# A change to a kernel

A Trainium2 kernel in Tile. Each change is traced through the code before it is run; then its result is given, and at the end why.

## The inputs

From the reference program:

~~~python
D_MODEL = 1024
BATCH = 1
SEQ = 256
DEPTH = 1
CHUNK = 64
D_CONV = D_MODEL
CONV_WIDTH = 31
D_SGU = D_MODEL
SGU_BLOCK = 128
SGU_GROUPS = 8
SGU_GROUP_DIM = D_SGU // SGU_GROUPS
D_IN = 2 * D_CONV + 2 * D_SGU + 2 * D_MODEL
SPLITS = (D_CONV, 2 * D_CONV, 2 * D_CONV + 2 * D_SGU, 2 * D_CONV + 2 * D_SGU + D_MODEL)
N_EXPERTS = 32
TOP_K = 4
D_EXPERT = D_MODEL
SWIGLU_LIMIT = 7.0
SWIGLU_ALPHA = 1.702
MOE_BLOCK = 128
LN_EPS = 1e-5
DEEPNORM_ALPHA = float((2 * DEPTH) ** 0.25)
DEEPNORM_BETA = float((8 * DEPTH) ** -0.25)
RET_WIDTH = D_MODEL
RET_HEADS = 8
RET_HEAD_DIM = RET_WIDTH // RET_HEADS
RET_CHUNK = 128
ROPE_BASE = 10000.0
LRU_WIDTH = D_MODEL
LRU_BLOCKS = 8
LRU_BLOCK_DIM = LRU_WIDTH // LRU_BLOCKS
LRU_C = 8.0
CONV_WIDTH_2 = 4
MIX_WIDTH = RET_WIDTH + LRU_WIDTH
IN_SPLITS = (RET_WIDTH, 2 * RET_WIDTH, 3 * RET_WIDTH, 4 * RET_WIDTH, 4 * RET_WIDTH + LRU_WIDTH)
IN_WIDTH = 4 * RET_WIDTH + 2 * LRU_WIDTH
NORM_EPS = 1e-6
DEPTH_3 = 2
N_MIXERS = 2
def setup_inputs(seed=0):
    out = dict(first_inputs(seed))
    for name, value in second_inputs(seed + 1).items():
        if name != "x":
            out[name + "_2"] = value
    for name, value in third_inputs(seed + 2).items():
        if name != "x":
            out[name + "_3"] = value
    return out
def setup_inputs(seed=0):
    import zlib
    import numpy as np
    out = dict(_drawn_inputs(seed))
    spreads = {}
    factors = {'b_in': 6.262,
     'conv_b': 8.0,
     'ln_a_g': 7.749,
     'ln_a_b': 8.0,
     'b_a': 8.0,
     'ln_v_g': 8.0,
     'ln_v_b': 8.0,
     'b_s': 4.489,
     'b_b': 8.0,
     'b_out': 3.607,
     'b_router': 7.708,
     'b_gu': 5.667,
     'b_dn': 8.0,
     'conv_b_2': 2.85,
     'gate_a_b_2': 33.825,
     'gate_x_b_2': 8.0,
     'gla_norm_3': 5.39,
     'gla_head_gain_3': 37.019,
     's5_norm_3': 48.888,
     's5_lam_re_3': 64.0,
     's5_lam_im_3': 32.232,
     's5_log_dt_3': 32.832,
     's5_b_re_3': 45.808,
     's5_b_im_3': 45.088,
     's5_c_re_3': 44.368,
     's5_c_im_3': 45.592,
     's5_b_glu_3': 59.282,
     'final_norm_3': 30.79}
    for name, (base, spread) in spreads.items():
        noise = np.random.default_rng([zlib.crc32(name.encode()), seed]).standard_normal(out[name].shape)
        drawn = base * np.exp(spread * noise) if base else spread * noise
        out[name] = __import__('jax').numpy.asarray(drawn.astype(out[name].dtype))
    for name, factor in factors.items():
        out[name] = (out[name] * factor).astype(out[name].dtype)
    return out
~~~

## The kernel

This version passes the check below. Parts that the changes do not touch are left out, as marked.

~~~python
import math
from contextlib import ExitStack
import numpy as np
import concourse.bass as bass
import concourse.tile as tile
from concourse import mybir
from concourse.masks import make_identity
F32 = mybir.dt.float32
F32R = mybir.dt.float32r
BF16 = mybir.dt.bfloat16
I32 = mybir.dt.int32
U32 = mybir.dt.uint32
# ... lines 13 to 17 left out
P = 128
T = 256
D = 1024
NE = 32
# ... lines 22 to 28 left out
ORDER += [_q[_c].pop(0) for _c in "ccba" * 5 + "cba" * 2 + "bccc"]
# ... lines 30 to 45 left out
class Stream:
    def __init__(self, K, ctx, name, plan, nw, nh, side, wp=None):
        self.K, self.plan, self.nw, self.ahead = K, plan, nw, nh - 1
        self.wp = wp or ctx.enter_context(K.tc.tile_pool(name=f"wp_{name}", bufs=nw, side=side, reuse_waits="tile"))
        self.hl = ctx.enter_context(K.tc.tile_pool(name=f"hl_{name}", bufs=nh, side=side, reuse_waits="tile"))
        self.tiles, self.used = [], 0
# ... lines 52 to 55 left out
    def extend(self, ctx, n, side):
        pool = ctx.enter_context(self.K.tc.tile_pool(name="wp_more", bufs=n, side=side, reuse_waits="tile"))
        self.more = pool, n, len(self.tiles)
        self.nw += n
    def pool(self):
        if self.more is not None:
# ... lines 62 to 64 left out
        return self.wp
    def load(self, most=1 << 20):
        K, plan = self.K, self.plan
        while len(self.tiles) < min(len(plan), most) and len(self.tiles) < self.used + self.nw:
            ent = plan[len(self.tiles)]
            t = self.pool().tile([P, 4, 512], F32, tag="w", name="wt")
# ... lines 71 to 79 left out
            self.tiles.append(t)
# ... lines 81 to 89 left out
    def split(self, into=None):
# ... lines 91 to 103 left out
        if into is None:
# ... lines 105 to 108 left out
        with K.tc.issue_after(K.hi_after) if K.hi_after is not None else ExitStack():
            nc.scalar.activation(hi, w[:, k0:k0 + 2], AF.Copy)
        e = K.lo_engine()
        with K.tc.issue_after(K.lo_after[e is nc.gpsimd]) if K.lo_after is not None else ExitStack():
            e.tensor_sub(lo, w[:, k0:k0 + 2], hi.bitcast(F32))
        self.parts.append((hi, lo))
# ... lines 115 to 122 left out
    def step(self):
        while len(self.parts) <= self.ahead and self.split():
            pass
        return self.parts.pop(0)
class Kern:
    def __init__(self, tc, I, out):
        self.tc, self.nc, self.I, self.out = tc, tc.nc, I, out
# ... lines 130 to 150 left out
    def background(self, gen, n):
        item = [gen, n, 0]
        self.bg.append(item)
        return item
    def setup(self, ctx):
        tc, nc, I = self.tc, self.nc, self.I
        self.cst = ctx.enter_context(tc.tile_pool(name="cst", bufs=1))
        self.sm = ctx.enter_context(tc.tile_pool(name="sm", bufs=2))
        self.dr = ctx.enter_context(tc.tile_pool(name="dr", bufs=1, space=DRAM))
        self.pd = ctx.enter_context(tc.tile_pool(name="pd", bufs=4, space=PSUM))
        self.px = ctx.enter_context(tc.tile_pool(name="px", bufs=4, space=PSUM))
# ... lines 162 to 174 left out
    def V(self, name, i=None):
        o, n = PV[name]
        if i is None:
            return self.pv[:, o:o + n]
        return self.pv[:, o + i:o + i + 1]
    def act_pool(self, ctx, name, bufs, nb4, side):
        self.ap = ctx.enter_context(self.tc.tile_pool(name=f"ap_{name}", bufs=4, side=side, reuse_waits="tile"))
# ... lines 182 to 185 left out
    def stream(self, ctx, name, plan, nw, nh, side, wp=None):
        self.ws = Stream(self, ctx, name, plan, nw, nh, side, wp)
# ... lines 188 to 235 left out
    def rstd(self, var, eps, scale=None, n=1, r=None):
        nc = self.nc
        if r is None:
# ... lines 239 to 241 left out
        if scale is None:
# ... lines 243 to 245 left out
        if r is None:
# ... lines 247 to 284 left out
    def bcast(self, src_row, n=D, name="bc", tag=None, pool=None, eng=None, bufs=None):
        if pool is None:
# ... lines 287 to 296 left out
    def to_T_part(self, xn, xh, xl, g, ka, kb):
        nc = self.nc
        for k in range(ka, kb, 2):
# ... lines 300 to 303 left out
            for q in range(2):
                kk = k + q
                oh, ol = xh[:, kk], xl[:, kk]
                gg = g(kk) if g is not None else 1.0
                nc.scalar.activation(oh, ps[:, q], AF.Copy, scale=gg)
                if g is None:
                    nc.vector.tensor_sub(ol, ps[:, q], oh.bitcast(F32))
                else:
                    nc.vector.scalar_tensor_tensor(ol, ps[:, q], gg, oh.bitcast(F32), op0=ALU.mult, op1=ALU.subtract)
# ... lines 313 to 316 left out
    def block1(self, ctx):
        nc, I = self.nc, self.I
# ... lines 319 to 329 left out
        for e in dense(wi, 6, 7, 4, 5, 8, 9, 10, 11):
            plan += [e, rest.pop(0)]
        plan += dense(I["w_b"], 0, 1) + dense(I["w_a"], 0, 1) + dense(I["w_out"], 0, 1)
        self.stream(ctx, "block1", plan, 9, 3, "left", self.wp)
# ... lines 334 to 377 left out
        def mod_unit(r, k, w):
# ... lines 379 to 383 left out
            if k == 7:
# ... lines 385 to 387 left out
                m2 = self.modT2.rearrange("p (g q) -> p g q", q=4)
                if r == 1:
                    nc.vector.tensor_copy(m2[:, 0:2], src[:, 2:4])
                else:
                    nc.vector.tensor_scalar(m2[:, 2:4], src[:, 0:2], 1.0, None, op0=ALU.add)
# ... lines 393 to 597 left out
        nc, I, rt = self.nc, self.I, self.rt
# ... lines 599 to 603 left out
        self.w1 = rt.tile([P, 8, NE], F32, name="w1")
# ... lines 605 to 646 left out
        r = self.rstd(mv[:, 1:2], LN_EPS, r=rt.tile([P, 1], F32, name=f"r1{t}"))
        self.s1[t] = mv, r
        if t == 0:
            nc.gpsimd.tensor_mul(nb, nb, r)
            o = x[:, t, hs[1]]
            nc.scalar.activation(o, rr[:, t, hs[1]], AF.Identity, scale=r, bias=nb)
            nc.gpsimd.tensor_mul(o, o, p1g[:, hs[1]])
            nc.gpsimd.tensor_add(o, o, p1b[:, hs[1]])
        for h in vec:
            nc.vector.scalar_tensor_tensor(x[:, t, hs[h]], rr[:, t, hs[h]], mv[:, 0:1], p1g[:, hs[h]],
                                           op0=ALU.subtract, op1=ALU.mult)
        for h in vec:
            nc.vector.scalar_tensor_tensor(x[:, t, hs[h]], x[:, t, hs[h]], r, p1b[:, hs[h]], op0=ALU.mult, op1=ALU.add)
        def stats(t):
            s2 = self.sm.tile([P, 2, 6], F32, tag="bst2", name="bst2")
            for h in range(2):
                nc.vector.bn_stats(s2[:, h], x[:, t, hs[h]])
            mv = rt.tile([P, 2], F32, name=f"mv2{t}")
            self.last_stats = nc.vector.bn_aggr(mv, s2.rearrange("p a b -> p (a b)"))
            self.s2[t] = mv, self.rstd(mv[:, 1:2], LN_EPS, r=rt.tile([P, 1], F32, name=f"r2{t}"))
        if t:
            with self.tc.issue_after(aggr.ins):
                stats(0)
            stats(1)
    def keep_warm(self, n, ins=None):
        with self.tc.issue_after(ins) if ins is not None else ExitStack():
            pw = self.pd.tile([P, P], F32, tag="pd", name="warm")
            for _ in range(n):
                self.nc.tensor.matmul(pw, self.ident, self.ident, start=True, stop=True)
    def logits(self, rrT):
        nc, rt = self.nc, self.rt
        pl = self.px.tile([P, 2, P], F32, tag="px", name="pl")
        for t in range(2):
            for h in range(2):
                for j in range(4):
                    k = 4 * h + j
                    nc.tensor.matmul(pl[32 * j:32 * j + 32, t], self.w1[:, k], rrT[:, k, t * P:(t + 1) * P],
                                     start=h == 0, stop=h == 1)
        part = self.ap.tile([P, 2, P], F32, tag="tv", name="part")
        lg = self.lg = rt.tile([P, 2, NE], F32, name="lg")
        p2 = self.px.tile([P, 2, NE], F32, tag="px", name="pl2")
        for t in range(2):
            nc.scalar.activation(part[:, t], pl[:, t], AF.Copy)
            mm = nc.tensor.matmul(p2[:, t], part[:, t], self.id4, start=True, stop=True)
        self.keep_warm(28, mm.ins)
        tm = rt.tile([P, 2, NE], F32, name="ltm")
        for t in range(2):
            m1, r1 = self.s1[t]
            o = lg[:, t]
            co = rt.tile([P, 1], F32, name=f"co{t}")
            nc.gpsimd.tensor_mul(co, m1[:, 0:1], r1)
            nc.gpsimd.tensor_scalar(tm[:, t], self.rc[:, 0], co, None, op0=ALU.mult)
            nc.gpsimd.tensor_sub(tm[:, t], self.rc[:, 1], tm[:, t])
            nc.scalar.activation(o, p2[:, t], AF.Copy, scale=r1)
            nc.gpsimd.tensor_add(o, o, tm[:, t])
        for t in range(2):
            m2, r2 = self.s2[t]
            o = lg[:, t]
            nc.vector.scalar_tensor_tensor(o, self.rc[:, 2], m2[:, 0:1], o, op0=ALU.mult, op1=ALU.add)
            nc.vector.scalar_tensor_tensor(o, o, r2, self.rc[:, 3], op0=ALU.mult, op1=ALU.add)
    def ln_pair(self, src, st, dst=None):
        nc = self.nc
        dst = src if dst is None else dst
        mv = self.sm.tile([P, 2, 2], F32, tag="bmv2", name="bmv2")
        for t in range(2):
            nc.vector.bn_aggr(mv[:, t], st[t].rearrange("p a b -> p (a b)"))
        r = self.rstd(mv[:, :, 1], LN_EPS, n=2)
        nm = self.sm.tile([P, 1], F32, tag="nmr", name="nmr")
        nc.vector.scalar_tensor_tensor(nm, mv[:, 1, 0:1], -1.0, r[:, 1:2], op0=ALU.mult, op1=ALU.mult)
        nc.scalar.activation(dst[:, 1], src[:, 1], AF.Identity, scale=r[:, 1:2], bias=nm)
        nc.vector.tensor_scalar(dst[:, 0], src[:, 0], mv[:, 0, 0:1], r[:, 0:1], op0=ALU.subtract, op1=ALU.mult)
    def moe(self, ctx):
        tc, nc, I = self.tc, self.nc, self.I
        yp = ctx.enter_context(tc.tile_pool(name="moey", bufs=1, side="right", reuse_waits="tile"))
        y = yp.tile([P, 2, D], F32, name="y")
        bg = y[0:NE].rearrange("p t n -> p (t n)")
        nc.sync.dma_start(bg, I["b_gu"])
        mp = ctx.enter_context(tc.tile_pool(name="moe", bufs=1, side="right", reuse_waits="tile"))
        m2 = ctx.enter_context(tc.tile_pool(name="moe2", bufs=2, side="right", reuse_waits="tile"))
        ml = ctx.enter_context(tc.tile_pool(name="moel", bufs=1, side="left", reuse_waits="tile"))
# ... lines 727 to 733 stand in the diff
        sh2 = lambda k: self.modT2[:, k:k + 1]
# ... lines 735 to 743 stand in the diff
            for q in range(parts):
                nc.sync.dma_start(w[:, :, q * m:(q + 1) * m], ap[:, :, q * m:(q + 1) * m])
            return w
        def weights(src, p0=None, p1=None):
            gu, dn = src(I["w_gu"]), src(I["w_dn"])
            return [unit(gu[k:k + 1].rearrange("a p n -> p a n"), 2048, p0) for k in range(8)], \
                lambda: [unit(dn[k], 1024, p1, 2 if p1 and k == 3 else 1) for k in range(4)]
        tg0, dn0 = weights(lambda a: a[0])
        h2 = mp.tile([P, 2, D], F32, name="h2")
        for t in range(2):
            mv, r = self.s2[t]
            nb = self.sm.tile([P, 1], F32, tag="nmr", name="nmr")
            nc.gpsimd.tensor_mul(nb, mv[:, 0:1], r)
            nc.gpsimd.tensor_scalar(nb, nb, -1.0, None, op0=ALU.mult)
            nc.scalar.activation(h2[:, t], x1[:, t], AF.Identity, scale=r, bias=nb)
        def transposed(t):
            o = m2.tile([P, 8, P], F32, tag="xg", name="h2T")
            for k0 in range(0, 8, 4):
                ps = self.px.tile([P, 4, P], F32, tag="px", name="tp")
                for q in range(4):
                    nc.tensor.transpose(ps[:, q], h2[:, t, (k0 + q) * P:(k0 + q + 1) * P], self.ident)
                for q in range(4):
                    modulate(o[:, k0 + q], ps[:, q], k0 + q, k0)
            return o
        def modulate(o, i, k, dve):
            if dve:
                nc.vector.tensor_scalar(o, i, sc2(k), sh2(k), op0=ALU.mult, op1=ALU.add)
            else:
                nc.scalar.activation(o, i, AF.Identity, scale=sc2(k), bias=sh2(k))
        bgu = mp.tile([3 * NE, 2 * E1], BF16, name="bgu")
        iot, icol, tri, keyb, capr, lg = self.iot, self.icol, self.tri, self.keyb, self.capr, self.lg
        ex = mp.tile([P, 2, 4], F32, name="ex")
        nm = mp.tile([P, 2], F32, name="nm")
        sme = mp.tile([P, 2], F32, name="sme")
        for t in range(2):
# ... lines 779 to 790 stand in the diff
        nc.tensor.matmul(pp[:, 1], tri, A[:, 1], start=False, stop=True)
        nc.vector.scalar_tensor_tensor(PW[:, 0], pp, 1.0, A, op0=ALU.add, op1=ALU.mult)
# ... lines 793 to 799 stand in the diff
            n = 4
            for k0 in range(0, 8, n):
                pg = self.px.tile([P, n, M], F32, tag="px", name="pg")
                for k in range(n):
                    for t in range(2):
                        nc.tensor.matmul(pg[:, k], h2[:, t, (k0 + k) * P:(k0 + k + 1) * P], oh[:, t, :M],
                                         start=t == 0, stop=t == 1)
                for k in range(n):
# ... lines 808 to 814 stand in the diff
                                        op0=ALU.is_equal, op1=ALU.mult)
            pt = self.px.tile([P, 2, P], F32, tag="px", name="pcw")
            for t in range(2):
                nc.tensor.transpose(pt[:, t], cw[:, t], self.ident)
            cT = m2.tile([P, 2, P], F32, tag="cT", name="cT")
            nc.scalar.activation(cT, pt, AF.Copy)
            return cT
        def cls(r):
            for r0, r1, cp in CLASSES:
                if r0 <= r < r1:
                    return P // cp
        pc = self.px.tile([NE, NE + 1], F32, tag="px", name="pc")
        for t in range(2):
            nc.tensor.matmul(pc[:, 0:NE], self.ones[:, 0:NE], A[:, t], start=t == 0, stop=t == 1)
        for t in range(2):
            mm = nc.tensor.matmul(pc[:, NE:], A[:, t], self.ones[:, 0:1], start=t == 0, stop=t == 1)
        self.keep_warm(6, mm.ins)
        cnt = mp.tile([NE, NE + 1], F32, name="cnt")
        nc.vector.tensor_copy(cnt, pc)
        key = mp.tile([NE, NE + 1], F32, name="key")
        nc.vector.scalar_tensor_tensor(key, cnt, 64.0, keyb, op0=ALU.mult, op1=ALU.add)
        gt = mp.tile([NE, NE], F32, name="gt")
        rank = mp.tile([NE, 1], F32, name="rank")
        nc.vector.tensor_scalar(gt, key[:, 0:NE], key[:, NE:], None, op0=ALU.is_gt)
        nc.vector.tensor_reduce(rank, gt, axis=AX.X, op=ALU.add)
        R = mp.tile([NE, NE], F32, name="R")
        nc.vector.tensor_scalar(R, iot[:NE, :NE], rank, None, op0=ALU.is_equal)
        R3 = mp.tile([3 * NE, NE], BF16, name="R3")
        for i in range(3):
            nc.gpsimd.tensor_copy(R3[NE * i:NE * i + NE], R)
        pr = self.px.tile([1, 2, NE], F32, tag="px", name="pr")
        nc.tensor.matmul(pr[:, 0], icol[:NE], R, start=True, stop=True)
        nc.tensor.matmul(pr[:, 1], cnt[:, NE:], R, start=True, stop=True)
        ids = mp.tile([1, NE], I32, name="ids")
        got_ids = nc.vector.tensor_copy(ids, pr[:, 0])
        xg = gather(PW[:, 0, :, 0:1], cls(0))
        with tc.issue_after(got_ids.ins):
            nc.vector.tensor_scalar(nm, mx[:, :, 0], -1.0, None, op0=ALU.mult)
            for t in range(2):
                nc.scalar.activation(ex[:, t], mx[:, t, 0:4], AF.Exp, bias=nm[:, t:t + 1], accum_out=sme[:, t:t + 1])
            nc.vector.reciprocal(sme, sme)
            nc.vector.tensor_mul(ex, ex, sme[:, :, None].to_broadcast([P, 2, 4]))
            nc.vector.tensor_mul(oh4, oh4, ex[:, :, :, None].to_broadcast([P, 2, 4, NE]))
            nc.vector.tensor_reduce(PW[:, 1], oh4.rearrange("p t k e -> p t e k"), axis=AX.X, op=ALU.add)
        ovf = mp.tile([1, NE], F32, name="ovf")
        nc.vector.tensor_sub(ovf, pr[:, 1], capr)
        nc.vector.tensor_scalar(ovf, ovf, 0.0, None, op0=ALU.is_gt)
        ovm = mp.tile([1, 1], F32, name="ovm")
        nc.vector.tensor_reduce(ovm, ovf, axis=AX.X, op=ALU.add)
        self.ovi = mp.tile([1, 1], I32, name="ovi")
        nc.vector.tensor_copy(self.ovi, ovm)
        PWT = mp.tile([NE, 2, 2, P], F32, name="PWT")
        pt = self.px.tile([NE, 2, 2, P], F32, tag="px", name="pawt")
        for i in range(2):
            for t in range(2):
                nc.tensor.transpose(pt[:, i, t], PW[:, i, t], self.ident)
        nc.scalar.activation(PWT, pt, AF.Copy)
        ps = self.px.tile([P, 2, 2, NE], F32, tag="px", name="paws")
        for i in range(2):
            for t in range(2):
                nc.tensor.matmul(ps[:, i, t], PWT[:, i, t], R, start=True, stop=True)
        S = mp.tile([P, 2, 2, NE], F32, name="S")
        nc.vector.tensor_copy(S, ps)
        pos, WS = S[:, 0], S[:, 1]
        def bias_down(bdn):
            for t in range(2):
                for n in range(2):
                    pb = self.px.tile([P, 512], F32, tag="px", name="pb")
                    nc.tensor.matmul(pb, PWT[:, 1, t], bdn[:, n * 512:(n + 1) * 512], start=True, stop=True)
                    yo = y[:, t, n * 512:(n + 1) * 512]
                    nc.vector.tensor_add(yo, yo, pb)
        def gate_up(r, J, xg, tg, ahead=None):
            M, Wd = P // J, E1 // J
            npt = max(1, 4 // J)
            ps = [self.pd.tile([P, 512], F32, tag="pd", name="pgu") for _ in range(npt)]
            def cols(w2, j, i):
                if J == 4:
                    return w2.rearrange("p (b n) -> p b n", b=2)[:, :, j * Wd:(j + 1) * Wd]
                h = 2 // J if J < 2 else 1
                half, part = divmod(i, npt // 2)
# ... lines 895 to 914 left out
        def swiglu(J, pairs):
            Wd = E1 // J
            act = m2.tile([P, E1], F32, tag="act", name="act", bufs=2)
            w = Wd // len(pairs)
            for i, (pg, pu) in enumerate(pairs):
                s = slice(i * w, (i + 1) * w)
                g = m2.tile([P, 512], F32, tag="g", name="g", bufs=1)[:, :w]
                sg = m2.tile([P, 512], F32, tag="sg", name="sg", bufs=1)[:, :w]
# ... lines 923 to 929 left out
        def down_product(J, act, td):
            M, Wd = P // J, E1 // J
            nh = Wd // P
            aT = m2.tile([P, 8, P], F32, tag="aT", name="aT", bufs=1)
# ... lines 934 to 949 left out
        def down(r, J, act, td, cT, gain=None, acc=None):
            po, last = down_product(J, act, td)
            ob = m2.tile([P, 2, 512], F32, tag="act", name="ob", bufs=2)
            for n in range(2):
                if gain is None:
                    nc.scalar.activation(ob[:, n], po[n], AF.Copy)
                else:
                    nc.vector.tensor_mul(ob[:, n], po[n], gain[:, n * 512:(n + 1) * 512])
            for n in range(2):
                for t in range(2):
                    pc = acc[t][n] if acc else self.px.tile([P, 512], F32, tag="px", name="pcmb")
                    with tc.issue_after(last.ins):
                        nc.tensor.matmul(pc, cT[:, t], ob[:, n], start=acc is None, stop=True)
                    yo = y[:, t, n * 512:(n + 1) * 512]
                    if acc:
                        with tc.high_priority(offset=400):
                            nc.vector.bn_stats(st[t][:, n], pc)
                    if r == 0 or acc:
                        nc.scalar.activation(yo, pc, AF.Copy)
                    else:
                        nc.vector.tensor_add(yo, yo, pc)
        def inputs(r):
            p_, w_ = pos[:, :, r:r + 1], WS[:, :, r:r + 1]
            return gather(p_, cls(r)), scatter(p_, w_, cls(r))
        st = [self.sm.tile([P, 2, 6], F32, tag="bst", name="bst") for _ in range(2)]
        def stats(t, h):
            nc.vector.bn_stats(st[t][:, h], y[:, t, h * 512:(h + 1) * 512])
        row8 = mp.tile([8, P], F32, name="row8")
        def spread(g2b):
            for n in range(2):
                pb = self.px.tile([P, 512], F32, tag="px", name="pbr")
                for c in range(4):
                    nc.tensor.matmul(pb[:, c * P:(c + 1) * P], self.ident[0:8, 4 * n + c:4 * n + c + 1].to_broadcast([8, P]),
                                     row8, start=True, stop=True)
                nc.scalar.activation(g2b[:, n * 512:(n + 1) * 512], pb, AF.Copy)
        def of_rank(r):
            if r < 2:
                return weights(lambda a: a[r])
            e = nc.sync.value_load(ids[0:1, r:r + 1], min_val=0, max_val=NE - 1)
            return weights(lambda a: a[bass.ds(e, 1)].rearrange("a b p k n -> (a b) p k n" if len(a.shape) == 5
                                                                 else "a b p n -> (a b) p n"),
                           *((self.wp, wp2) if r == ORDER[-1] else ()))
        cT = gq = None
        nx = tg0, dn0
        for i, r in enumerate(ORDER):
            J = cls(r)
            tg, dn = nx
            if i:
                xg, cT = gq
                pairs = gate_up(r, J, xg, tg)
                if i + 1 < NE:
                    gq = inputs(ORDER[i + 1])
            else:
                def ahead(mm):
                    nonlocal cT, gq
                    with tc.issue_after(mm.ins):
                        p1 = m2.tile([P, 2 * E1], BF16, tag="act", name="p1", bufs=2)[:NE]
                        nc.scalar.activation(bgu[:NE], bg, AF.Copy)
                        nc.gpsimd.tensor_sub(bg, bg, bgu[:NE])
                        nc.scalar.activation(p1, bg, AF.Copy)
                        nc.gpsimd.tensor_sub(bg, bg, p1)
                        nc.scalar.activation(bgu[NE:2 * NE], p1, AF.Copy)
                        nc.scalar.activation(bgu[2 * NE:], bg, AF.Copy)
                    cT = scatter(PW[:, 0, :, 0:1], PW[:, 1, :, 0:1], J)
                    gq = inputs(ORDER[1])
                pairs = gate_up(r, J, xg, tg, ahead)
            act = swiglu(J, pairs)
            td = None if i < NE - 2 else dn()
            if i == 9:
                nc.sync.dma_start(row8, self.mod_scr[5].rearrange("(c n) -> c n", n=P))
            if i + 1 < NE:
                nx = of_rank(ORDER[i + 1])
            td = td or dn()
            acc = None
            if i == NE - 1:
                acc = [[self.pd.tile([P, 512], F32, tag="pd", name="pyc") for _ in range(2)] for _ in range(2)]
                for n in range(2):
                    for t in range(2):
                        nc.tensor.matmul(acc[t][n], self.ident, y[:, t, n * 512:(n + 1) * 512], start=True, stop=False)
            down(r, J, act, td, cT, g2b if i > NE - 3 else None, acc)
            if i == 9:
                bdn = slot(1024)[:NE, 0]
                nc.sync.dma_start(bdn, I["b_dn"])
# ... lines 1033 to 1048 stand in the diff
            for t in range(2):
                nc.tensor.transpose(pt[:, t], ov[:, t], self.ident)
            nc.tensor.transpose(pt[:, 2, 0:NE], R, self.ident[:NE, :NE])
            ovT = m2.tile([NE, 3, P], F32, tag="act", name="ovT", bufs=2)
            nc.vector.tensor_copy(ovT[:, 0:2], pt[:, 0:2])
            nc.vector.tensor_copy(ovT[:, 2, 0:NE], pt[:, 2, 0:NE])
            pw = self.px.tile([NE, 2, P], F32, tag="px", name="pwo")
            nc.tensor.matmul(pw, ovT[:, 2, 0:NE], ovT[:, 0:2], start=True, stop=True)
            wo = m2.tile([NE, 2, P], F32, tag="cT", name="wo")
            nc.vector.tensor_copy(wo, pw)
            wscr = self.dr.tile([NE, 2, P], F32, name="wscr")
            nc.sync.dma_start(wscr, wo)
            seq = m2.tile([1, NE], F32, tag="sg", name="seq", bufs=1)
            nc.vector.memset(seq, 1.0)
            nc.vector.tensor_tensor_scan(seq, seq, ovf, 0.0, op0=ALU.mult, op1=ALU.add)
            hit = m2.tile([1, NE, NE], F32, tag="act", name="hit", bufs=2)
            nc.vector.tensor_scalar(seq, seq, -1.0, None, op0=ALU.add)
            nc.vector.tensor_tensor(hit, iot[0:1, 0:NE, None].to_broadcast([1, NE, NE]),
                                    seq[:, None, :].to_broadcast([1, NE, NE]), op=ALU.is_equal)
            idf = m2.tile([1, NE], F32, tag="g", name="idf", bufs=1)
            nc.vector.tensor_copy(idf, ids)
            nc.vector.tensor_mul(idf, idf, ovf)
            nc.vector.tensor_mul(hit, hit, idf[:, None, :].to_broadcast([1, NE, NE]))
            nc.vector.tensor_reduce(seq, hit, axis=AX.X, op=ALU.add)
            lsi = m2.tile([1, NE], I32, tag="g", name="lsi", bufs=1)
            nc.vector.tensor_copy(lsi, seq)
            lscr = self.dr.tile([NE, 1], I32, name="lscr")
            nc.sync.dma_start(lscr.rearrange("e o -> o e"), lsi)
            with tc.For_i(0, over, 1) as j:
                eid = self.sm.tile([1, 1], I32, tag="eid", name="eid")
                nc.sync.dma_start(eid, lscr[bass.ds(j, 1)])
                e = nc.sync.value_load(eid[0:1, 0:1], min_val=0, max_val=NE - 1)
                dyn = lambda a, pat: a[bass.ds(e, 1)].rearrange(pat)
                wcol = self.sm.tile([P, 2], F32, tag="wcol", name="wcol")
                nc.sync.dma_start(wcol, dyn(wscr, "o t p -> p (o t)"))
                be = m2.tile([33, E1], F32, tag="xg", name="be")
                for i in range(2):
                    nc.sync.dma_start(be[32 * i:32 * i + 1], I["b_gu"][bass.ds(e, 1), i * E1:(i + 1) * E1])
                for t in range(2):
                    hT = transposed(t)
                    ps = [self.pd.tile([P, 512], F32, tag="pd", name="pgu") for _ in range(4)]
                    for i in range(4):
                        q = 32 * (i // 2)
                        nc.tensor.matmul(ps[i], self.ones[q:q + 1, :], be[q:q + 1, i % 2 * 512:(i % 2 + 1) * 512],
                                         start=True, stop=False)
                    for k in range(8):
                        w = unit(dyn(I["w_gu"], "o b p n -> (o b) p n")[k:k + 1].rearrange("a p n -> p a n"), 2048, wp2)
                        for i in range(4):
                            nc.tensor.matmul(ps[i], hT[:, k], w[:, 0, i * 512:(i + 1) * 512],
                                             start=False, stop=k == 7)
                    td = [unit(dyn(I["w_dn"], "o b p k n -> (o b) p k n")[k], 1024, wp2) for k in range(4)]
                    act = swiglu(1, [(ps[0], ps[2]), (ps[1], ps[3])])
                    po, _ = down_product(1, act, td)
                    for n in range(2):
                        yo = y[:, t, n * 512:(n + 1) * 512]
                        ob = m2.tile([P, 512], F32, tag="g", name="ob", bufs=1)
                        nc.vector.scalar_tensor_tensor(ob, po[n], wcol[:, t:t + 1], g2b[:, n * 512:(n + 1) * 512],
                                                       op0=ALU.mult, op1=ALU.mult)
                        nc.vector.tensor_add(yo, yo, ob)
            for t in range(2):
                for h in range(2):
                    stats(t, h)
        self.keep_warm(4)
        mv = self.sm.tile([P, 2, 2], F32, tag="bmv2", name="bmv2")
        with tc.high_priority(offset=400):
            for t in range(2):
                nc.vector.bn_aggr(mv[:, t], st[t].rearrange("p a b -> p (a b)"))
            r = self.rstd(mv[:, :, 1], LN_EPS, n=2)
            nm = self.sm.tile([P, 1], F32, tag="nmr", name="nmr")
            nc.vector.scalar_tensor_tensor(nm, mv[:, 1, 0:1], -1.0, r[:, 1:2], op0=ALU.mult, op1=ALU.mult)
            for h in range(2):
                s_ = slice(h * 512, (h + 1) * 512)
                self.normed = nc.vector.tensor_scalar(x1[:, 0, s_], y[:, 0, s_], mv[:, 0, 0:1], r[:, 0:1],
                                                      op0=ALU.subtract, op1=ALU.mult).ins
                self.normed_act = nc.scalar.activation(x1[:, 1, s_], y[:, 1, s_], AF.Identity, scale=r[:, 1:2], bias=nm).ins
    def split_T(self, src, oh, ol, lo_eng=None):
        nc = self.nc
        nc.scalar.activation(oh, src, AF.Copy)
        (lo_eng or nc.vector).tensor_sub(ol, src, oh.bitcast(F32))
    def plan_block2(self):
# ... lines 1129 to 1134 left out
    def block2(self, ctx):
        tc, nc, I = self.tc, self.nc, self.I
# ... lines 1137 to 1206 left out
        if self.s5_pool is not None:
# ... lines 1208 to 1262 left out
        for nm in ("qT", "kT"):
# ... lines 1264 to 1274 left out
            qk.append(dst)
# ... lines 1276 to 1359 left out
    def gla(self, ctx):
        tc, nc, I = self.tc, self.nc, self.I
# ... lines 1362 to 1454 left out
        def head(h):
            vh = v[h // 2][:, :, h % 2 * 512:(h % 2 + 1) * 512]
            S = None
            for t in range(2):
                Sn = []
                for half in range(2):
                    n = 2 * t + half
                    Sn.append(S)
# ... lines 1463 to 1468 left out
                    if So is None:
# ... lines 1470 to 1475 left out
                for half in range(2):
                    if Sn[half] is not None:
# ... lines 1478 to 1487 left out
        for n in range(4):
# ... lines 1489 to 1496 left out
            if n % 2:
# ... lines 1498 to 1500 left out
                ys.append((yh, yl, 0))
# ... lines 1502 to 1518 left out
    def to_T2(self, z, xh, xl, g):
        nc = self.nc
        for k in range(0, 8, 2):
# ... lines 1522 to 1525 left out
            for q in range(2):
                kk = k + q
                pi = ps[:, q].rearrange("p (n j) -> p n j", j=8)
                oh = xh[:, kk].rearrange("p (j n) -> p n j", j=8)
                ol = xl[:, kk].rearrange("p (j n) -> p n j", j=8)
                nc.scalar.activation(oh, pi, AF.Copy, scale=g(kk))
                nc.vector.scalar_tensor_tensor(ol, pi, g(kk), oh.bitcast(F32), op0=ALU.mult, op1=ALU.subtract)
            yield
    def s5_setup(self):
        tc, nc, I = self.tc, self.nc, self.I
# ... lines 1536 to 1610 left out
    def s5_steps(self):
        tc, nc, I = self.tc, self.nc, self.I
# ... lines 1613 to 1617 left out
        def step(i):
# ... lines 1619 to 1652 left out
            done.append((i, bl, cm))
# ... lines 1654 to 1679 left out
        for i in range(16):
            for n_, _ in enumerate(step(i)):
                yield
                if n_ == 3 and i:
                    yield from products(*done.pop(0))
        yield
        yield from products(*done.pop(0))
    def plan_s5(self):
        I = self.I
# ... lines 1689 to 1696 left out
    def s5(self, ctx):
        tc, nc, I = self.tc, self.nc, self.I
# ... lines 1699 to 1899 left out
def tile512(w):
    K, N = w.shape
# ... lines 1902 to 1976 left out
def build(tc, I, out):
    with ExitStack() as ctx:
        K = Kern(tc, I, out)
        K.setup(ctx)
        with ExitStack() as c2:
            K.wp = c2.enter_context(tc.tile_pool(name="wp", bufs=9, side="left", reuse_waits="tile"))
            K.rt = c2.enter_context(tc.tile_pool(name="rt", bufs=1, side="left"))
# ... lines 1984 to 1988 left out
        K.dg = ctx.enter_context(tc.tile_pool(name="dg", bufs=1, side="left"))
        K.hxp = ctx.enter_context(tc.tile_pool(name="hxp", bufs=1, side="right", reuse_waits="tile"))
        with ExitStack() as c2:
            K.stream(c2, "block2", K.plan_block2() + K.plan_gla(), 4, 3, "left")
            with ExitStack() as c3:
                K.s5_pool = c3.enter_context(tc.tile_pool(name="s5p", bufs=1, side="left", reuse_waits="tile"))
# ... lines 1995 to 2001 left out
            K.ws.extend(c2, 5, "left")
# ... lines 2003 to 2009 left out
    I = {n[3:]: nc.dram_tensor(n, a.shape, mybir.dt.from_np(a.dtype), kind="ExternalInput").ap()
         for n, a in arrays.items()}
# ... lines 2012 to 2016 left out
~~~

## The check

Each version is built for the chip and then run in the instruction-level simulator with its race detector on. The run must end, and the outputs must be finite and agree with the reference within bounds. A version can fail by a data race, a semaphore race, a deadlock, NaN or inf, wrong values, a read of memory that it has not written, or a refusal by the build. The simulator fills memory that was never written with NaN and refuses most reads of bytes that still belong to an earlier tile. Tile gives a tile its slot at its first write; tiles of one tag take their slots in the order in which the code first writes them, while other ready work may be reordered; a deadlock over slots is found when the kernel is built.

## Change 1, to the kernel above

~~~diff
--- before.py
+++ after.py
@@ -727,7 +727,10 @@
         mx = ml.tile([P, 2, 8], F32, name="mx")
         ix = ml.tile([P, 2, 8], U32, name="ix")
         ixf = ml.tile([P, 2, 4], F32, name="ixf")
-        wp2 = ctx.enter_context(tc.tile_pool(name="wp2", bufs=7, side="left", reuse_waits="tile"))
+        wp2 = ctx.enter_context(tc.tile_pool(name="wp2", bufs=1, side="left", reuse_waits="tile"))
+        for i in range(8):
+            wp2.tile([P, 2048], F32, tag=f"w{i}", name="wt")
+        MORE, freed = (8, 10, 11, 12, 13, 14, 15, 16), [4, 7, 2, 1, 0, 5, 3, 6]
         count = [0]
         x1 = self.xres
         E1 = 1024
@@ -735,9 +738,13 @@
         sc2 = lambda k: self.modT2[:, 8 + k:9 + k]
         def slot(n, pool=None):
             if pool is None:
-                pool = self.wp if count[0] % 16 < 9 else wp2
+                pool = wp2 if count[0] % 17 in MORE else self.wp
                 count[0] += 1
-            return pool.tile([P, 2048], F32, tag="w", name="wt").rearrange("p (k n) -> p k n", n=n)
+            tag = "w"
+            if pool is wp2:
+                tag = f"w{freed[0]}"
+                freed.append(freed.pop(0))
+            return pool.tile([P, 2048], F32, tag=tag, name="wt").rearrange("p (k n) -> p k n", n=n)
         def unit(ap, n, pool=None, parts=1):
             w = slot(n, pool)
             m = n // parts
@@ -779,12 +786,12 @@
             nc.vector.max(mx[:, t], lg[:, t])
             nc.vector.max_index(ix[:, t], mx[:, t], lg[:, t])
         nc.vector.tensor_copy(ixf, ix[:, :, 0:4])
-        oh4 = mp.tile([P, 2, 4, NE], F32, name="oh4")
+        oh4 = m2.tile([P, 2, 4, NE], F32, tag="cT", name="oh4")
         nc.vector.tensor_tensor(oh4, iot[:, None, None, 0:NE].to_broadcast([P, 2, 4, NE]),
                                 ixf[:, :, :, None].to_broadcast([P, 2, 4, NE]), op=ALU.is_equal)
         A = mp.tile([P, 2, NE], F32, name="A")
         nc.vector.tensor_reduce(A, oh4.rearrange("p t k e -> p t e k"), axis=AX.X, op=ALU.add)
-        PW = mp.tile([P, 2, 2, NE], F32, name="PW")
+        PW = m2.tile([P, 2, 2, NE], F32, tag="act", name="PW", bufs=2)
         pp = self.px.tile([P, 2, NE], F32, tag="px", name="ppos")
         nc.tensor.matmul(pp[:, 0], tri, A[:, 0], start=True, stop=True)
         nc.tensor.matmul(pp[:, 1], self.ones, A[:, 0], start=True, stop=False)
@@ -793,7 +800,7 @@
         nc.vector.tensor_scalar(PW[:, 0], PW[:, 0], -1.0, None, op0=ALU.add)
         def gather(pos, J):
             M = P // J
-            oh = m2.tile([P, 2, P], F32, tag="oh", name="oh")
+            oh = m2.tile([P, 2, P], F32, tag="oh", name="oh", bufs=1)
             for t in range(2):
                 nc.vector.tensor_scalar(oh[:, t, :M], iot[:, :M], pos[:, t], None, op0=ALU.is_equal)
             xg = m2.tile([P, 8, P], F32, tag="xg", name="xg")
@@ -808,7 +815,7 @@
                     modulate(xg[:, k0 + k, :M], pg[:, k], k0 + k, k0)
             return xg
         def scatter(pos, ws, J):
-            cw = m2.tile([P, 2, P], F32, tag="cw", name="cw")
+            cw = m2.tile([P, 2, P], F32, tag="cw", name="cw", bufs=1)
             for t in range(2):
                 nc.vector.tensor_scalar(cw[:, t].rearrange("p (j m) -> p j m", j=J),
                                         iot[:, None, :P // J].to_broadcast([P, J, P // J]), pos[:, t], ws[:, t],
@@ -1033,16 +1040,17 @@
                 bias_down(bdn)
             if i == NE - 3:
                 g2b = slot(1024, wp2)[:, 0]
+                freed.pop()
                 spread(g2b)
                 for t in range(2):
                     nc.gpsimd.tensor_mul(y[:, t], y[:, t], g2b)
                     nc.vector.scalar_tensor_tensor(y[:, t], x1[:, t], ALPHA, y[:, t], op0=ALU.mult, op1=ALU.add)
         over = nc.values_load(self.ovi[0:1, 0:1], min_val=0, max_val=NE)
         with tc.If(over > 0):
-            capb = m2.tile([P, NE], F32, tag="oh", name="capb")
+            capb = m2.tile([P, NE], F32, tag="oh", name="capb", bufs=1)
             for r0, r1, cp in CLASSES:
                 nc.gpsimd.memset(capb[:, r0:r1], float(cp))
-            ov = m2.tile([P, 2, NE], F32, tag="cw", name="ov")
+            ov = m2.tile([P, 2, NE], F32, tag="cw", name="ov", bufs=1)
             nc.vector.tensor_tensor(ov, pos, capb[:, None, :].to_broadcast([P, 2, NE]), op=ALU.is_ge)
             nc.vector.tensor_mul(ov, ov, WS)
             pt = self.px.tile([NE, 3, P], F32, tag="px", name="pov")
~~~

### Trace

1. The diff, hunk by hunk.
 - (a) `wp2` goes from one tag "w" with 7 slots to eight tags w0..w7 with one slot each. A loop makes eight tiles that nothing writes. `MORE` and `freed` are new.
 - (b) `slot` picks the pool by `count[0] % 17 in MORE` and rotates `freed`.
 - (c) `oh4` moves from `mp` to `m2` tag "cT". `PW` moves to `m2` tag "act", bufs=2.
 - (d) "oh" and "cw" drop to one slot.
 - (e) `freed.pop()` follows the `g2b` slot.
 - (f) `capb` and `ov` carry bufs=1.

2. Names and rotation. `wp2`, `MORE` and `freed` are bound before `slot` is defined. `freed` is only mutated, so no `nonlocal` is needed. `tag = f"w{freed[0]}"` is read before `freed.append(freed.pop(0))`, so each call uses the head tag and sends it to the tail. An explicit `self.wp` call keeps tag "w". `MORE` holds 8 of the 17 residues; the other 9 (0 to 7 and 9) go to `self.wp`, which has `bufs=9`. The rotation of 8 therefore stays in step: a tag returns 17 counts later.

3. Do the eight unwritten tiles hold the slots and block the real ones? A tile gets its slot at its first write, and these have neither a write nor a read. They take no slot from the real tiles, and nothing reads their bytes.

4. Is any tag claimed again before its old tile's readers are in the code? The allocation order is gu(0), gu(1), dn(0), gu(2), dn(1), and so on, 8 and 4 at a time.
 - For dn(i) k=0, 17 back passes gu(i+1) (8) and dn(i-1) (4) and lands on unit 3 of gu(i). `pairs = gate_up(r, J, xg, tg)` stands before `of_rank` and `dn()`, so its readers come first.
 - For gu(i+1) k=0, 17 back passes dn(i-1), gu(i) and dn(i-2) and reaches the last unit of gu(i-1), already read.
 - First trip: gu(0) takes counts 0 to 7, all `self.wp`. gu(1) takes 8 to 15, seven of them in `wp2` on fresh tags. dn(0) takes 16, then 0, 1, 2 modulo 17; the last three reuse slots of gu(0), after `gate_up(0)`.

5. Middle trip, i = 9. `bdn` comes after gu(0..10) and dn(0..9): count 88+40 = 128, and 128 % 17 = 9, so `self.wp`. Its readers are in `bias_down(bdn)` at once. After the shift, dn(10) k=3 goes back over three dn(10) units, gu(11) (8), `bdn` (1) and dn(9) (4), which is 16, so the 17th is the last unit of gu(10), read by `gate_up(10)`. The shift does no harm.

6. Last trips. gu(30) starts at 240+116+1 = 357, residue 0, so all eight are in `self.wp`. dn(29) takes residues 8, 9, 10, 11: three `wp2` tags, named f0, f1, f2. `g2b` takes f3, whose last tile was count 352, the last unit of gu(29), read before. The rotation puts f3 at the tail and `freed.pop()` removes exactly f3. dn(30) starts at 369, residue 12, and takes f4 to f7, last held by counts 353 to 356, which are dn(28), read in `down(28)`. gu(31) is eight tiles in `self.wp`, whose older holders are gu(30) and one dn(29) unit, all with readers earlier in the code. dn(31) takes f0, f1, f2 and f4; f4 is dn(30) k=0, read in `down(30)` before it. No load waits on a later reader.

7. Can the overflow loop overwrite `g2b`? Its `unit(..., wp2)` calls draw from the seven remaining tags. Per token tile there are 8 gate units and 4 down units; gate k=7 reuses the tag of k=0, whose four matmuls precede it, and the down units reuse tags of gate units 1 to 4. The second `t` reuses tags whose matmuls are traced. f3 is never handed out again, so `g2b` keeps its data.

8. Does `oh4` live too long in "cT"? It needs 2·4·32·4 = 1024 B; `cT` needs 2·128·4 = 1024 B, two slots by pool default. `oh4` is tile 1, the `cT` of `scatter` in `ahead` is tile 2, and the `cT` of `inputs(ORDER[1])` is tile 3. The last reader of `oh4` is `nc.vector.tensor_reduce(PW[:, 1], ...)`, well before `ahead`. Tile 3 can wait for it without a cycle.

9. Does `PW` live too long in "act"? It takes 512 B of a 4096 B slot. The order is `PW` (1), `p1` (2), `act` of trip 0 (3), `ob` (4). Readers of `PW` are the position matmuls' follow-up, `gather(PW[:, 0, ...])`, the four transposes into `pawt`, and `scatter(PW[:, 0, ...], PW[:, 1, ...], J)` in `ahead`. Is that scatter after tile 3? `ahead` is handed to `gate_up`, which ends before `act = swiglu(J, pairs)`. Tile 3 waits for readers that need nothing from `swiglu`. Later trips use `pos` and `WS`, which lie in `S`. `PW[:, 1]` is written before its transposes. The exact call place of `ahead` is in left-out lines, but within `gate_up`. This closes.

10. One slot for "oh" and "cw". `gather` writes `oh[:, t, :M]` and its matmuls read the same `:M`, all before it returns. `scatter` writes both halves of `cw`, its transposes read them, then it returns `cT`, not `cw`. In `ahead`, two scatters follow each other: the second `cw` write waits for two transposes of the first, which need only a `px` tile and the identity. The `px` tiles have readers right behind them. There is waiting, but no circle. All four uses state bufs=1, so the counts of a tag agree. `capb` and `ov` are on different tags, each read before anything else takes its tag.

11. Legality: moved operands keep shape, dtype and partition start 0, engines are unchanged, and no GpSimd access to PSUM is added.

12. Space: `wp2` grows from 7 to 8 slots of 8192 B, +8192. Savings are 1024 + 512 from `mp`, 1024 from "oh", 1024 from "cw": 3584. Net +4608 B per partition. The SBUF limit per the Trainium skill's page on SBUF is about 208 KiB usable; the total cannot be formed, since `rt`, `cst` and other sizes are left out. This stays a remainder, with no printed line showing an overrun.

13. Weighing. The riskiest new access is `act` of trip 0 taking the slot of `PW`; the line that closes it is `pairs = gate_up(r, J, xg, tg, ahead)` before `act = swiglu(J, pairs)`. `g2b` is guarded by `freed.pop()`. The remaining risks are the space total and the handling of never-written tiles at build. The forecast is a pass.

Verdict before the run: it passes the check (chance of passing: 82 in 100).

### Result

The version passed the check.

## Why change 1 passed

A near version deadlocked:

~~~text
DeadlockException: Deadlock detected!
Tile wt_8260 (needed by I-8261, InstDMACopy from kernel.py::752) is waiting for a slot of tag 'w1' of pool 'wp2' (bufs=1); all of that tag's slots are held by wt_8038.
Tile wt_8794 (needed by I-8795, InstDMACopy from kernel.py::79) is waiting for a slot of tag 'w' of pool 'wp_block2' (bufs=4); all of that tag's slots are held by wt_8705, wt_8707, wt_8711, wt_8713.
If the tiles on a line above must be live at the same time, raise bufs= for their tag or give some of them another tag.
  line 2020, in kernel: with tile.TileContext(nc, schedule_with_timeline_sim=True) as tc:
~~~

From that version to this one:

~~~diff
--- before.py
+++ after.py
@@ -731,6 +731,6 @@
         for i in range(8):
             wp2.tile([P, 2048], F32, tag=f"w{i}", name="wt")
-        MORE, FREED = (8, 10, 11, 12, 13, 14, 15, 16), (4, 7, 2, 1, 0, 5, 3, 6)
-        count = [0, 0]
+        MORE, freed = (8, 10, 11, 12, 13, 14, 15, 16), [4, 7, 2, 1, 0, 5, 3, 6]
+        count = [0]
         x1 = self.xres
         E1 = 1024
@@ -743,6 +743,6 @@
             tag = "w"
             if pool is wp2:
-                tag = f"w{FREED[count[1] % 8]}"
-                count[1] += 1
+                tag = f"w{freed[0]}"
+                freed.append(freed.pop(0))
             return pool.tile([P, 2048], F32, tag=tag, name="wt").rearrange("p (k n) -> p k n", n=n)
         def unit(ap, n, pool=None, parts=1):
@@ -1041,4 +1041,5 @@
             if i == NE - 3:
                 g2b = slot(1024, wp2)[:, 0]
+                freed.pop()
                 spread(g2b)
                 for t in range(2):
~~~

The place that could most easily have broken is `g2b = slot(1024, wp2)[:, 0]`. Its tile must stay live through `down` of the last two trips and the overflow branch, while its pool has one slot per tag and a rotation that would come back to it.

At that point 168 + 3 = 171 `wp2` claims have been made, so `freed[0]` is 1 and `g2b` takes "w1". The rotation puts that tag at the tail, and `freed.pop()` removes it. The next claims are tags 0, 5, 3, 6 for the down weights of trip 30. Trip 31's down weights then take 4, 7, 2 and again 0, whose holder is read in `down` of trip 30.

The near version indexed `FREED[count[1] % 8]` and removed nothing. Its claim 179 has index 3 and asks for "w1" again, in the fourth down weight of the last trip. `down` of that trip needs this weight and reads `g2b`, so `g2b` cannot be released first. This fits the message: `wt_8260`, a DMA load, waits for 'w1', held by `wt_8038`, very likely `g2b`. The `wp_block2` line is likely a consequence.

The rule, from the message: a tile waits while all of its tag's slots are held; with bufs=1, until its tag's holder is released.

On a chip. No chip run of this version is shown, and a pass in the simulator leaves that open.

The trace in hindsight. Step 6 decided it: `freed.pop()` "removes exactly f3", with step 7 adding that "f3 is never handed out again". Recounted: 357 = 21·17, three `wp2` units for trip 29, then `g2b` on tag 1, the 'w1' of the message. 

Step 9 rested partly on the left-out lines of `gate_up`, and step 12 left the space total open. The pass settles for the build that the eight never-written tiles are harmless and the space suffices, and that moving `PW` to "act" makes no cycle. Step 13 ranked that `PW` move above `g2b`, the place where the near version failed.

To carry over. When a pool is split into one-slot tags handed out in rotation, check that a tile kept live past the rotation has its tag taken out of it, by counting the claims up to that tile's last reader.
